# A change to a kernel

A Trainium2 kernel in raw Bass. Each change is traced through the code before it is run; then its result is given, and at the end why.

## The inputs

From the reference program:

~~~python
D_MODEL = 1024
BATCH = 1
SEQ = 1024
DEPTH = 2
N_MIXERS = 2
ROPE_THETA = 500000.0
NORM_EPS = 1e-6
Q_BLOCK = 128
MLA_HEADS = 16
MLA_Q_LORA = 384
MLA_KV_LORA = 256
MLA_NOPE = 64
MLA_ROPE = 32
MLA_V = 64
MLA_QK = MLA_NOPE + MLA_ROPE
MLA_DOWN = MLA_Q_LORA + MLA_KV_LORA + MLA_ROPE
DIFF_HEADS = 8
DIFF_HEAD_DIM = 64
DIFF_V = 2 * DIFF_HEAD_DIM
DIFF_ROPE = DIFF_HEAD_DIM // 4
DIFF_QK_WIDTH = DIFF_HEADS * 2 * DIFF_HEAD_DIM
DIFF_V_WIDTH = DIFF_HEADS * DIFF_V
DIFF_QKV = 2 * DIFF_QK_WIDTH + DIFF_V_WIDTH
D_FF = 2816
CONV_WIDTH = 3
N_MLA_LAYERS = (DEPTH + N_MIXERS - 1) // N_MIXERS
N_DIFF_LAYERS = DEPTH // N_MIXERS
kernel_name = 'hybrid_mla_diffattn_convffn_encoder'
_drawn_inputs = setup_inputs
def setup_inputs(seed: int = 0) -> dict:
    key = jax.random.key(seed)
    ks = jax.random.split(key, 24)
    f32 = jnp.float32
    def dense(k, lead, fan_in, fan_out):
        return jax.random.normal(k, lead + (fan_in, fan_out), f32) * fan_in ** -0.5
    def gain(k, shape):
        return 1.0 + 0.02 * jax.random.normal(k, shape, f32)
    na, nb = (N_MLA_LAYERS,), (N_DIFF_LAYERS,)
    return {
        'x': jax.random.normal(ks[0], (BATCH, SEQ, D_MODEL), f32),
        'positions': jnp.broadcast_to(jnp.arange(SEQ, dtype=jnp.int32), (BATCH, SEQ)),
        'attn_norm_g': gain(ks[1], (DEPTH, D_MODEL)),
        'ffn_norm_g': gain(ks[2], (DEPTH, D_MODEL)),
        'final_norm_g': gain(ks[3], (D_MODEL,)),
        'mla_w_down': dense(ks[4], na, D_MODEL, MLA_DOWN),
        'mla_q_norm_g': gain(ks[5], na + (MLA_Q_LORA,)),
        'mla_kv_norm_g': gain(ks[6], na + (MLA_KV_LORA,)),
        'mla_w_uq': dense(ks[7], na, MLA_Q_LORA, MLA_HEADS * MLA_QK),
        'mla_w_ukv': dense(ks[8], na, MLA_KV_LORA, MLA_HEADS * (MLA_NOPE + MLA_V)),
        'mla_w_o': dense(ks[9], na, MLA_HEADS * MLA_V, D_MODEL),
        'diff_w_qkv': dense(ks[10], nb, D_MODEL, DIFF_QKV),
        'diff_lam_q1': 0.1 * jax.random.normal(ks[11], nb + (DIFF_HEAD_DIM,), f32),
        'diff_lam_k1': 0.1 * jax.random.normal(ks[12], nb + (DIFF_HEAD_DIM,), f32),
        'diff_lam_q2': 0.1 * jax.random.normal(ks[13], nb + (DIFF_HEAD_DIM,), f32),
        'diff_lam_k2': 0.1 * jax.random.normal(ks[14], nb + (DIFF_HEAD_DIM,), f32),
        'diff_w_o': dense(ks[15], nb, DIFF_V_WIDTH, D_MODEL),
        'ffn_w_up': dense(ks[16], (DEPTH,), D_MODEL, 2 * D_FF),
        'ffn_conv_w': jax.random.normal(ks[17], (DEPTH, CONV_WIDTH, 2 * D_FF), f32) * CONV_WIDTH ** -0.5,
        'ffn_conv_b': 0.02 * jax.random.normal(ks[18], (DEPTH, 2 * D_FF), f32),
        'ffn_w_down': dense(ks[19], (DEPTH,), D_FF, D_MODEL),
    }
def setup_inputs(seed=0):
    import zlib
    import numpy as np
    out = dict(_drawn_inputs(seed))
    spreads = {}
    factors = {'final_norm_g': 26.928,
     'mla_q_norm_g': 8.0,
     'mla_kv_norm_g': 8.0,
     'diff_lam_k2': 146.992,
     'ffn_norm_g': 8.0,
     'diff_lam_q1': 14.074,
     'diff_lam_k1': 38.126,
     'diff_lam_q2': 25.392,
     'ffn_conv_b': 8.0,
     'diff_w_qkv': 3.197,
     'diff_w_o': 3.214}
    for name, (base, spread) in spreads.items():
        noise = np.random.default_rng([zlib.crc32(name.encode()), seed]).standard_normal(out[name].shape)
        drawn = base * np.exp(spread * noise) if base else spread * noise
        out[name] = __import__('jax').numpy.asarray(drawn.astype(out[name].dtype))
    for name, factor in factors.items():
        out[name] = (out[name] * factor).astype(out[name].dtype)
    return out
~~~

## The kernel

This version passes the check below. Parts that the changes do not touch are left out, as marked.

~~~python
import math
from contextlib import ExitStack
import numpy as np
import concourse.bass as bass
from concourse import mybir
F32 = mybir.dt.float32
F32R = mybir.dt.float32r
I32 = mybir.dt.int32
ACT = mybir.ActivationFunctionType
ALU = mybir.AluOpType
AX_X = mybir.AxisListType.X
P = 128
D_MODEL = 1024
SEQ = 1024
HALF = 512
KT = D_MODEL // P
# ... lines 17 to 24 left out
MLA_SCALE = MLA_QK ** -0.5
# ... lines 26 to 32 left out
FT = D_FF // P
# ... lines 34 to 37 left out
V_CONV_W = V_CKV_G + CKV
# ... lines 39 to 60 left out
C_IDENT, C_PAIR, C_ROPE = 0, P, 2 * P
# ... lines 62 to 75 left out
def flat(ap):
    return ap.rearrange("p a n -> p (a n)")
def by_half(buf, first=0):
    return lambda k, half: buf[:, first + k, half * HALF:(half + 1) * HALF]
class Norm:
    def __init__(self, sem, tag, n, width, stat, per_tile=False):
        self.n, self.width, self.stat, self.per_tile = n, width, stat, per_tile
        self.steps = [(k, h) for k in range(n) for h in range(2)] if per_tile else \
# ... lines 84 to 87 left out
        self.rstd_ready, self.spread = sem(tag + "_rstd_ready"), sem(tag + "_rstd_spread")
        self.scaled_ready, self.hi_ready = sem(tag + "_scaled_ready"), sem(tag + "_hi_ready")
# ... lines 90 to 93 left out
    def scale_in(self, x, gain, hi, lo, scaled, psum_rstd, x_ready=None):
        self.x, self.gain, self.hi, self.lo = x, gain, hi, lo
# ... lines 96 to 98 left out
    def lo_count(self, k, half):
        done = self.steps[:self.step_no(k, half) + 1]
        return sum(1 for q, _ in done if q % 2 == k % 2)
    def scaled_part(self, k, half):
        return self.scaled[k % len(self.scaled)][:, half * HALF:(half + 1) * HALF]
    def stat_cols(self, k):
        return self.stat[:, QT * k:QT * (k + 1)] if self.per_tile else self.stat[:, 0:QT]
# ... lines 106 to 117 left out
def norm_act(act, nm, between=None):
    for i, (k, half) in enumerate(nm.steps):
# ... lines 120 to 141 left out
def norm_scale(dve, nm, k, half):
    cols = slice(half * HALF, (half + 1) * HALF)
    dve.wait_ge(nm.spread, (2 * k if nm.per_tile else 0) + half + 1)
    if nm.x_ready:
        nm.x_ready(dve, k)
    last = k - len(nm.scaled)
    if nm.hi is not None and last >= 0:
        dve.wait_ge(nm.hi_ready, nm.step_no(last, half) + 1)
        dve.wait_ge(nm.lo_odd if last % 2 else nm.lo_even, nm.lo_count(last, half))
    rstd = nm.psum_rstd[k % len(nm.psum_rstd)]
    dve.scalar_tensor_tensor(nm.scaled_part(k, half), nm.x(k)[:, cols], nm.gain(k), rstd[:, cols],
                             ALU.mult, ALU.mult).then_inc(nm.scaled_ready, 1)
def norm_dve(dve, nm):
    late = None
    for k, half in nm.steps:
        norm_scale(dve, nm, k, half)
        if late:
            norm_low(dve, nm, *late, nm.lo_odd)
        late = (k, half) if nm.hi is not None and k % 2 else None
    if late:
        norm_low(dve, nm, *late, nm.lo_odd)
def norm_pool(pool, nm, between=None):
    for i, (k, half) in enumerate(nm.steps):
# ... lines 165 to 168 left out
def norm_sum(pe, nm, ones, added=None):
    pe.wait_ge(nm.sq_added, nm.n if added is None else added)
    for t in range(QT):
        mm = pe.matmul(nm.psum_sum[:, t:t + 1], nm.acc[:, t * P:(t + 1) * P], ones[:, 0:1],
                       start=(t == 0), stop=(t == QT - 1), skip_group_check=True)
# ... lines 174 to 177 left out
    for i, (squares, half, ready, count) in enumerate(parts):
# ... lines 179 to 183 left out
def norm_spread(pe, nm, ident):
    pe.wait_ge(nm.rstd_ready, 1)
    for k in range(nm.n if nm.per_tile else 1):
        if nm.per_tile:
            need(pe, nm.scaled_ready, 2 * (k - 1))
        out = nm.psum_rstd[k % len(nm.psum_rstd)]
        for t in range(QT):
            mm = pe.matmul(out[:, t * P:(t + 1) * P], nm.stat_cols(k)[:, t:t + 1].to_broadcast([P, P]),
                           ident, start=(t % 4 == 0), stop=(t % 4 == 3), skip_group_check=True)
            if t % 4 == 3:
                mm.then_inc(nm.spread, 1)
# ... lines 195 to 197 left out
        self.nm, self.x, self.hh, self.hl, self.gain = nm, x, hh, hl, gain
# ... lines 199 to 230 left out
    def __init__(self, sem, tag, space, used=None, count=lambda n: n, total=0):
# ... lines 232 to 234 left out
        self.used, self.count = used or sem(tag + "_used"), count
# ... lines 236 to 239 left out
        self.slots, self.sources = slots, sources
# ... lines 241 to 257 left out
def split_high(act, w, n, used=None):
# ... lines 259 to 277 left out
        self.steps = 0
        self.table_done, self.filled = sem(tag + "_table_done"), sem(tag + "_filled")
def rope_step(dve, r, ins):
    r.steps += 1
    ins.then_inc(r.chain, 1)
    dve.wait_ge(r.chain, r.steps)
# ... lines 284 to 304 left out
def rope_sines(act, r, cst, tables, which):
    sign = cst[:, C_ROPE + 3:C_ROPE + 4]
    for i in which:
        table, to, rows = tables[i]
        act.activation(table[to, :], r.ang[rows, :], ACT.Sin, scale=sign[rows, :]).then_inc(r.table_done, 1)
def rope_tables(latent_table, diff_tables):
    parts = [(latent_table, slice(64, P), slice(64, P))]
    for rows, table in ((slice(0, 32), diff_tables[0]), (slice(32, 64), diff_tables[1])):
        parts += [(table, slice(q, q + 32), rows) for q in (0, 64)]
    return parts
def project_phase(nc, tag, x, hh, hl, w_dram, cst, ones, attn_dram, outputs, x_dram, spill_dram, nm, out_norm, slots,
                  ahead):
    with ExitStack() as c:
        def sb(name, shape, dt):
            return c.enter_context(nc.sbuf_tensor(tag + name, shape, dt))
        def sem(name):
            return nc.alloc_semaphore(name=tag + name)
        o_raw = sb("o_raw", [P, KT, SEQ], F32) if outputs is None else outputs
        x_loaded, x_spilled = sem("x_loaded"), sem("x_spilled")
        o_loaded = [sem(f"o_loaded{k}") for k in range(KT)] if outputs is None else None
# ... lines 325 to 333 left out
        slots = slots + [WeightSlot(sem, "third", third)]
# ... lines 335 to 338 left out
        normed = nm is not None
        if normed:
            scaled = [nc.alloc_sbuf_tensor_at(f"{tag}scaled{i}", [P, SEQ], F32, offset=RAW_AT + 4 * SEQ * i)
                      for i in range(3)]
            rstd = c.enter_context(nc.psum_tensor(tag + "rstd", [P, SEQ], F32))
            nm.scale_in(lambda k: o_raw[:, k, :], lambda k: 1.0 - LAM_INIT,
                        by_half(hh), by_half(hl), [q[:] for q in scaled],
                        [rstd[:], total[:]], x_ready=lambda e, k: e.wait_ge(o_loaded[k], 16))
        block = c.enter_context(nc.Block())
        @block.sync
        def _(sp):
            if outputs is None:
                for k in range(KT):
                    sp.dma_start(o_raw[:, k, :], attn_dram[k]).then_inc(o_loaded[k], 16)
            sp.dma_start(slots[2].raw[:], w_dram[2]).then_inc(slots[2].loaded, 16)
            sp.dma_start(x[:], x_dram).then_inc(x_loaded, 16)
            def spill(m):
                sp.wait_ge(out_added, KT + 1 if m == KT - 1 else m + 1)
                sp.dma_start(spill_dram[:, m, :], x[:, m, :]).then_inc(x_spilled, 16)
            for m in range(3, KT):
                load_weight(sp, slots[m % 3], m // 3, w_dram[m])
                if m >= 5:
                    spill(m - 5)
            ahead.load(sp, slots)
            for m in range(KT - 5, KT):
                spill(m)
            sp.wait_ge(x_spilled, 16 * KT)
        @block.scalar
        def _(act):
            if normed:
                norm_act(act, nm)
            else:
                for k in range(KT):
                    act.activation(hh[:, k, 0:HALF], o_raw[:, k, 0:HALF], ACT.Copy).then_inc(o_hi, 1)
                for k in range(KT):
                    act.activation(hh[:, k, HALF:SEQ], o_raw[:, k, HALF:SEQ], ACT.Copy).then_inc(o_hi, 1)
            act.activation(warm[:], ones[:, 0:1], ACT.Sqrt)
            def square(m):
                act.wait_ge(out_added, m + 1)
                act.activation(sq[m % 2][:], out_norm.x(m), ACT.Square).then_inc(out_norm.sq_ready, 1)
            def split(m):
                split_high(act, slots[m % 3], m // 3)
            split(2)
            split(3)
            square(0)
            split(4)
            for m in range(5, KT):
                square(m - 4)
                split(m)
            for m in range(KT - 4, KT - 1):
                square(m)
            ahead.split_high(act, slots)
            for half in range(2):
                cols = slice(half * HALF, (half + 1) * HALF)
                act.wait_ge(out_added, KT + half)
                act.activation(sq[1][:, cols], out_norm.x(KT - 1)[:, cols], ACT.Square).then_inc(out_norm.sq_ready, 1)
            norm_root(act, out_norm)
        @block.gpsimd
        def _(pool):
            if normed:
                norm_pool(pool, nm)
            pool.memset(sq_acc[:], 0.0).then_inc(out_norm.sq_added, 1)
            for m in range(2, KT):
                split_low(pool, slots[m % 3], m // 3)
            ahead.split_low(pool)
        @block.vector
        def _(dve):
            if normed:
                norm_dve(dve, nm)
            else:
                for half in range(2):
                    for k in range(KT):
                        cols = slice(half * HALF, (half + 1) * HALF)
                        dve.wait_ge(o_hi, KT * half + k + 1)
                        dve.tensor_tensor(hl[:, k, cols], o_raw[:, k, cols], hh[:, k, cols].bitcast(F32),
                                          ALU.subtract).then_inc(o_lo, 1)
            dve.wait_ge(x_loaded, 16)
            def add(m):
                dve.wait_ge(slots[m % 3].used, m // 3 + 1)
                dve.tensor_tensor(x[:, m, :], x[:, m, :], acc[m % 2][:], ALU.add).then_inc(out_added, 1)
            def add_last(half):
                cols = slice(half * HALF, (half + 1) * HALF)
                if half == 0:
                    dve.wait_ge(left_ready, 1)
                else:
                    dve.wait_ge(slots[(KT - 1) % 3].used, (KT - 1) // 3 + 1)
                xm = x[:, KT - 1, cols]
                dve.tensor_tensor(xm, xm, acc[1][:, cols], ALU.add).then_inc(out_added, 1)
            def add_square(m, cols=slice(0, SEQ)):
                dve.wait_ge(out_norm.sq_ready, m + 1)
                dve.wait_ge(out_norm.sq_added, m + 1)
                dve.tensor_tensor(sq_acc[:, cols], sq_acc[:, cols], sq[m % 2][:, cols], ALU.add) \
                   .then_inc(out_norm.sq_added, 1)
            for m in range(2):
                add(m)
            for m in range(2, KT - 1):
                add_square(m - 2)
                add(m)
            for m in range(KT - 3, KT - 1):
                add_square(m)
            add_last(0)
            add_square(KT - 1, slice(0, HALF))
            add_last(1)
            norm_mean(dve, out_norm)
            norm_rstd(dve, out_norm)
        @block.tensor
        def _(pe):
            ident = cst[:, C_IDENT:C_IDENT + P]
            if normed:
                norm_spread(pe, nm, ident)
            def column(m, half, k):
                w, cols = slots[m % 3], slice(half * HALF, (half + 1) * HALF)
                return three_passes(pe, acc[m % 2][:, cols], w.hi[:, k, :], w.lo[:, k, :], hh[:, k, cols], hl[:, k, cols],
                                    k == 0, k == KT - 1)
# ... lines 453 to 467 stand in the diff
                for half in range(2):
                    for k in range(KT):
                        mm = column(m, half, k)
                    if m == KT - 1 and half == 0:
                        mm.then_inc(left_ready, 1)
                mm.then_inc(slots[m % 3].used, 1)
            first_units()
            for m in range(2, KT):
                unit(m)
            norm_sum_halves(pe, out_norm, ones, KT, KT + 1)
class LastUse:
    def __init__(self, hi_done, lo_done, total, used, count):
        self.hi_done, self.lo_done, self.total, self.used, self.count = hi_done, lo_done, total, used, count
# ... lines 481 to 499 left out
class UpBlocks:
    def __init__(self, nc, layer, spaces):
        def at(name, shape, dt, offset):
            return nc.alloc_sbuf_tensor_at(f"up{layer}_{name}", shape, dt, offset=offset)
        def sem(name):
            return nc.alloc_semaphore(name=f"up{layer}_{name}")
# ... lines 506 to 511 left out
        first, second = slice(0, 4), slice(4, 8)
# ... lines 513 to 520 left out
        first, second = slice(0, 4), slice(4, 8)
# ... lines 522 to 525 left out
def add_sums(pool, w, p, par, loaded):
    pool.wait_ge(w.raw_loaded[par], loaded)
    pool.tensor_tensor(w.block_raw(par, "S1"), w.block_raw(par, "A21"), w.block_raw(par, "A22"),
                       ALU.add).then_inc(w.summed, 1)
# ... lines 530 to 535 left out
def block_high(act, w, p, par, name):
    act.activation(w.hi[name], w.block_raw(par, name), ACT.Copy).then_inc(w.hi_done, 1)
# ... lines 538 to 541 left out
class UpAhead:
# ... lines 543 to 551 left out
    def split_high(self, act, old):
# ... lines 553 to 556 left out
        act.wait_ge(old[0].used, old[0].count(old[0].total))
# ... lines 558 to 564 left out
def ffn_phase(nc, layer, x, x_out, x_dram, y_dram, up_dram, down_dram, vecs, cst, ones, nm, out_norm, unscaled, blocks, spaces,
              ahead):
    tag = f"ffn{layer}_"
    with ExitStack() as c:
        def at(name, shape, dt, offset):
            return nc.alloc_sbuf_tensor_at(tag + name, shape, dt, offset=offset)
        def sem(name):
            return nc.alloc_semaphore(name=tag + name)
# ... lines 573 to 665 left out
        block = c.enter_context(nc.Block())
        @block.sync
        def _(sp):
# ... lines 669 to 726 left out
        def _(act):
# ... lines 728 to 738 left out
            def centre(s, q, par):
                act.activation(conv[:, s, :], value if s else gate(par), ACT.Identity,
                               bias=vec(V_CONV_B + 2 * FT * layer, s, q),
                               scale=vec(V_CONV_W + 2 * FT * (3 * layer + 1), s, q)).then_inc(centre_done[s], 1)
# ... lines 743 to 812 left out
            def step(g, s, m):
# ... lines 814 to 839 left out
        def _(pool):
# ... lines 841 to 875 left out
            def step(g, s, m):
# ... lines 877 to 899 left out
        def _(dve):
# ... lines 901 to 1077 left out
def mla_down_phase(nc, x, hh, hl, down_dram, x_dram, pos_dram, vecs_dram, consts_dram, table_dram, vecs, cst, ones, lat, table,
                   raw, factor, acc, nkv, value, slots, ahead):
    tag = "mdn_"
    with ExitStack() as c:
# ... lines 1082 to 1085 left out
        def psum(name, cols):
            return c.enter_context(nc.psum_tensor(tag + name, [P, cols], F32))
# ... lines 1088 to 1092 left out
        slots = slots + [WeightSlot(sem, "third", third)]
# ... lines 1094 to 1099 left out
        rstd = psum("rstd", SEQ)
        total_cols = total[:, 0:QT]
        nm = Norm(sem, "mn", KT, D_MODEL, stat[0])
# ... lines 1103 to 1112 left out
        nm.psum_rstd = [rstd[:]]
        UNIT_USE = ((0, 0), (1, 0), (2, 0), (1, 1), (0, 1), (1, 2))
        def gain(k):
            return vecs[:, V_ATTN_G + k:V_ATTN_G + k + 1]
        block = c.enter_context(nc.Block())
        @block.sync
        def _(sp):
            def load_x(k):
                sp.dma_start(x[:, k, :], x_dram[:, k, :]).then_inc(x_loaded[k], 16)
            load_weight(sp, slots[0], 0, down_dram[0])
            sp.dma_start(vecs[:], vecs_dram).then_inc(vecs_loaded, 16)
            load_x(0)
            load_weight(sp, slots[1], 0, down_dram[1])
            for k in range(1, KT):
                load_x(k)
            sp.dma_start(cst[:], consts_dram).then_inc(consts_loaded, 16)
            for m in range(2, MLA_UNITS - 1):
                load_weight(sp, slots[UNIT_USE[m][0]], UNIT_USE[m][1], down_dram[m])
            sp.wait_ge(x_lo, KT)
            sp.wait_ge(nm.sq_ready, KT)
            sp.dma_start(r.pos, pos_dram.partition_broadcast(P)).then_inc(pos_loaded, 16)
            sp.wait_ge(slots[2].used, 1)
            value.load(sp)
            m = MLA_UNITS - 1
            load_weight(sp, slots[UNIT_USE[m][0]], UNIT_USE[m][1], down_dram[m])
            ahead.load(sp, [slots[0]] * 3)
            sp.wait_ge(r.table_done, 5)
            for i in range(2):
                sp.dma_start(table_dram[i], tables[i]).then_inc(tables_stored, 16)
            sp.wait_ge(tables_stored, 32)
        @block.scalar
        def _(act):
# ... lines 1145 to 1195 left out
        def _(pool):
            def unit_low(m):
                split_low(pool, slots[UNIT_USE[m][0]], UNIT_USE[m][1])
            unit_low(0)
            for m in range(2, 5):
                unit_low(m)
            pool.wait_ge(x_lo, KT)
            pool.wait_ge(nm.sq_ready, KT)
            rope_pool(pool, r, table, tables)
            for k in (0, 2):
                norm_low(pool, nq, k, 0, nq.lo_even)
            ahead.split_low(pool)
            for k in (0, 2):
                norm_low(pool, nq, k, 1, nq.lo_even)
            norm_low(pool, nkv, 0, 0, nkv.lo_even)
        @block.vector
        def _(dve):
# ... lines 1213 to 1261 left out
        def _(pe):
            ident = cst[:, C_IDENT:C_IDENT + P]
            def column(m, half, k):
                w, cols = slots[UNIT_USE[m][0]], slice(half * HALF, (half + 1) * HALF)
                return three_passes(pe, acc[m % 2][:, cols], w.hi[:, k, :], w.lo[:, k, :], hh[:, k, cols],
                                    hl[:, k, cols], k == 0, k == KT - 1)
# ... lines 1268 to 1303 left out
class ValueWeights:
    def __init__(self, nc, source):
        def sem(name):
            return nc.alloc_semaphore(name="values_" + name)
# ... lines 1308 to 1320 left out
def mla_attention_phase(nc, lat, table, q_dram, key_dram, cst, outputs, s_ps, factor, nkv, value, wq, wk, proj_ready, ahead):
    tag = "mat_"
    LAG_T, LAG_V = 2, 5
# ... lines 1324 to 1328 left out
    with ExitStack() as c:
        def sb(name, shape, dt):
            return c.enter_context(nc.sbuf_tensor(tag + name, shape, dt))
        def sem(name):
            return nc.alloc_semaphore(name=tag + name)
        def psum(name, cols):
            return c.enter_context(nc.psum_tensor(tag + name, [P, cols], F32))
# ... lines 1336 to 1343 left out
        o_part = sb("o_part", [P, 2 * P], F32)
# ... lines 1345 to 1350 left out
        o_ps, proj_ps = psum("o", HALF), psum("proj", HALF)
# ... lines 1352 to 1354 left out
        turned, pt_hi_done, pt_lo_done, o_ready, o_part_done, o_added = [
# ... lines 1356 to 1360 left out
        v_hi_done, v_lo_done, odd_key_hi, odd_key_lo = [
            sem(n) for n in ("v_hi_done", "v_lo_done", "odd_key_hi", "odd_key_lo")]
# ... lines 1363 to 1384 left out
        def pair_of(h, parity):
            return (h - parity) // 2
        block = c.enter_context(nc.Block())
        @block.sync
        def _(sp):
            def load(w, n, source, tile):
                load_weight(sp, w, n, source[bass.ds(tile, 1)].rearrange("a p k m -> (a p) k m"))
            with sp.Fori(1, MLA_HEADS // 2) as i:
                load(wq[0], i, q_dram, 2 * i)
                load(wk, i, key_dram, i)
                load(wq[1], i, q_dram, 2 * i + 1)
            for w in (wk, wq[1]):
                sp.wait_ge(w.hi_done, MLA_HEADS // 2)
                sp.wait_ge(w.lo_done, MLA_HEADS // 2)
            ahead.load(sp, (wq[0], None))
        @block.scalar
        def _(act):
# ... lines 1402 to 1405 left out
            def take_k(h, half):
# ... lines 1407 to 1410 left out
                act.activation(k32[0:64, cols], proj_ps[64:P, :], ACT.Copy).then_inc(proj_act, 1)
            def take_odd_key(h):
                need(act, scores_ready, HT * h)
                act.wait_ge(proj_act, h + 2)
                act.activation(lat.key_hi[1][0:64, :], k32[0:64, :], ACT.Copy).then_inc(odd_key_hi, 1)
            def take_v(h, parity):
# ... lines 1417 to 1419 left out
                act.activation(v[parity][:, :, MLA_V:2 * MLA_V], head_values(h, parity), ACT.Copy).then_inc(v_hi_done, 1)
            def turn_back(n, t, pair):
# ... lines 1422 to 1424 left out
                for half in range(2):
                    act.wait_ge(turned, 2 * n + (half + 1))
                    act.activation(pt[:, 4 * half:4 * half + 4, (t % 2) * P:(t % 2 + 1) * P],
                                   turn_ps[half][:].rearrange("p (k m) -> p k m", m=P),
                                   ACT.Copy).then_inc(pt_hi_done, 1)
            def take_o(p):
                act.wait_ge(o_ready, p + 1)
                act.activation(o_part[0:64, :], o_ps[64:P, 0:2 * P], ACT.Copy).then_inc(o_part_done, 1)
# ... lines 1433 to 1436 left out
            def slot(h, parity, t, n, first, scores, more):
                if not (first and t < LAG_T) and (scores or t < LAG_T):
                    turn_back(n - LAG_T, (t - LAG_T) % HT, 4 * h + (t - LAG_T) // 2)
                if scores:
# ... lines 1441 to 1443 left out
                    act.activation(probs[t % 4][:], s_ps[t % 2][:], ACT.Exp, bias=shift[:, col:col + 1],
                                   scale=MLA_SCALE, accum_out=row_sum[:, col:col + 1]).then_inc(exp_done, 1)
# ... lines 1446 to 1467 left out
            def values_out(j):
                act.wait_ge(values_ready, j + 1)
                act.activation(*value_tiles(j), ACT.Copy).then_inc(values_act, 1)
            def shared_key_high():
                act.wait_ge(key_summed, 1)
                for b in range(2):
                    act.activation(lat.key_hi[b][64:P, :], s_ps[1][64:P, :], ACT.Copy).then_inc(key_hi, 1)
# ... lines 1475 to 1490 left out
            for t in range(LAG_V - 1):
                slot(MLA_HEADS, 0, t, HT * MLA_HEADS + t, False, False, False)
        @block.gpsimd
        def _(pool):
# ... lines 1495 to 1499 left out
            def head(h, parity, first, last):
                for t in range(HT):
# ... lines 1502 to 1506 left out
                    pool.tensor_tensor(passed[:], inv_sum[:, col:col + 1], inv_sum[:, col:col + 1],
                                       ALU.mult).then_inc(passed_on, 1)
                    pool.tensor_scalar(probs[t % 4][:], probs[t % 4][:], inv_sum[:, col:col + 1], 1.0,
                                       ALU.mult, ALU.mult).then_inc(probs_scaled, 1)
# ... lines 1511 to 1526 left out
            def low_v(h, parity):
                pool.wait_ge(v_hi_done, h + 1)
                pool.tensor_tensor(v[parity][:, :, 2 * MLA_V:3 * MLA_V], head_values(h, parity),
                                   v[parity][:, :, MLA_V:2 * MLA_V].bitcast(F32), ALU.subtract).then_inc(v_lo_done, 1)
# ... lines 1531 to 1537 left out
        @block.vector
        def _(dve):
            def take_q(h, parity, half):
                dve.wait_ge(proj_ready, use_q(h, parity, half) + 1)
                need(dve, q_lo_done, 2 * h + half)
                dve.tensor_tensor(q32[:], proj_ps[:], table[:, half * HALF:(half + 1) * HALF],
                                  ALU.mult).then_inc(proj_taken, 1)
            def take_k(h, half):
                cols = slice(half * HALF, (half + 1) * HALF)
                dve.wait_ge(proj_act, h + (half + 1))
# ... lines 1548 to 1553 stand in the diff
                    dve.wait_ge(scores_ready, n + 1)
                    dve.tensor_reduce(row_max[:, col:col + 1], s_ps[t % 2][:], AX_X, ALU.max,
                                      negate=True).then_inc(max_ready, 1)
                    dve.wait_ge(max_ready, n + 1)
                    dve.tensor_scalar(shift[:, col:col + 1], row_max[:, col:col + 1], MLA_SCALE, None,
                                      ALU.mult).then_inc(shift_ready, 1)
                if not (first and t == 0) and (scores or t == 0):
                    col = (parity * HT + t - 1) % (2 * HT)
                    dve.wait_ge(exp_done, n)
                    dve.reciprocal(inv_sum[:, col:col + 1], row_sum[:, col:col + 1]).then_inc(inv_ready, 1)
                if not (first and t < LAG_T) and (scores or t < LAG_T):
                    m, tm = n - LAG_T, (t - LAG_T) % HT
                    b = (tm // 2) % 2
                    for half in range(2):
                        dve.wait_ge(pt_hi_done, 2 * m + (half + 1))
# ... lines 1569 to 1586 stand in the diff
                    take_k(h + 1, K_SLOTS.index(t))
            def head(h, parity, first, last):
                for t in range(HT):
                    slot(h, parity, t, HT * h + t, first, True, not last)
            def values_out(j):
                dve.wait_ge(values_ready, j + 1)
                dve.tensor_copy(*value_tiles(j)).then_inc(values_dve, 1)
# ... lines 1594 to 1598 left out
            for k in range(CKV):
                norm_scale(dve, nkv, k, 1)
            take_q(0, 0, 0)
            norm_low(dve, nkv, 1, 1, nkv.lo_odd)
            dve.tensor_tensor(k32[:], s_ps[1][:], table[:], ALU.mult).then_inc(key_turned, 1)
            dve.wait_ge(key_turned, 1)
            dve.tensor_tensor(k32[:], k32[:], factor[:], ALU.mult).then_inc(key_turned, 1)
# ... lines 1606 to 1618 left out
            for t in range(LAG_V - 1):
                slot(MLA_HEADS, 0, t, HT * MLA_HEADS + t, False, False, False)
        @block.tensor
        def _(pe):
# ... lines 1623 to 1637 left out
            def slot(h, parity, t, n, first, scores, more):
                if scores:
                    q0 = t * P
# ... lines 1641 to 1651 left out
                    for half in range(2):
                        cols = slice(half * HALF, (half + 1) * HALF)
                        mm = three_passes(pe, s_ps[t % 2][:, cols], q_hi[parity][:, q0:q0 + P],
                                          q_lo[parity][:, q0:q0 + P], lat.key_hi[parity][:, cols],
                                          lat.key_lo[parity][:, cols], True, True)
                    mm.then_inc(scores_ready, 1)
                if not (first and t < LAG_T) and (scores or t < LAG_T):
# ... lines 1659 to 1663 left out
                    for half in range(2):
                        need(pe, pt_lo_done, 2 * m + (half - 1))
                        for k in range(4):
                            key = (4 * half + k) * P
                            mm = pe.transpose(turn_ps[half][:, k * P:(k + 1) * P],
                                              probs[tm % 4][:, key:key + P], cst[:, C_IDENT:C_IDENT + P])
                        mm.then_inc(turned, 1)
                if t % 2 == 1 and not (first and t < LAG_V):
# ... lines 1672 to 1674 left out
                    if t == LAG_V:
                        pe.wait_ge(v_lo_done, h + 1)
# ... lines 1677 to 1736 left out
def latent_attention(nc, space, weight_spaces, x_dram, pos_dram, vecs_dram, consts_dram, down_dram, q_dram, key_dram, value_dram, table_dram,
                     vecs, cst, ones, ahead):
    def sem(name):
        return nc.alloc_semaphore(name=name)
    slots = [WeightSlot(sem, f"mdn_w{i}", weight_spaces[i], total=(2, 3)[i]) for i in range(2)]
# ... lines 1742 to 1746 left out
    with ExitStack() as c:
        def sb(name, shape, dt):
            return c.enter_context(nc.sbuf_tensor(name, shape, dt))
# ... lines 1750 to 1754 left out
        with nc.sbuf_tensor("mdn_hh", [P, KT, SEQ], F32R) as hh, nc.sbuf_tensor("mdn_hl", [P, KT, SEQ], F32R) as hl:
# ... lines 1756 to 1761 left out
def diff_attention_phase(nc, x, hh, hl, w_dram, table_dram, lam_dram, x_dram, attn_dram, vecs, cst, ones, nm, unscaled, pending,
                         o_norm, slots, proj_ready, ahead):
    tag = "dif_"
    LAG_V = 5
    HT = QT
    with ExitStack() as c:
        def sb(name, shape, dt):
            return c.enter_context(nc.sbuf_tensor(tag + name, shape, dt))
        def sem(name):
            return nc.alloc_semaphore(name=tag + name)
        def psum(name, cols):
            return c.enter_context(nc.psum_tensor(tag + name, [P, cols], F32))
# ... lines 1774 to 1791 left out
        through = sb("through", [P, 1], F32)
# ... lines 1793 to 1797 left out
        o_ps, proj_ps = psum("o", HALF), psum("proj", HALF)
# ... lines 1799 to 1804 left out
        (proj_taken, v_hi_done, shuffled, cos_done, sine_done, rotated_ready, rot_hi, q_lo_done, k_lo_done) = [
            sem(n) for n in ("proj_taken", "v_hi_done", "shuffled", "cos_done", "sine_done",
                             "rotated", "rot_hi", "q_lo_done", "k_lo_done")]
# ... lines 1808 to 1812 left out
        nm.acc, nm.psum_sum, nm.psum_rstd = unscaled.total, s_ps[1][:, 0:QT], [s_ps[1][:]]
# ... lines 1814 to 1862 left out
        block = c.enter_context(nc.Block())
        @block.sync
        def _(sp):
            def load(w, n, h, part):
                load_weight(sp, w, n, w_dram[bass.ds(3 * h + part, 1)].rearrange("a p k m -> (a p) k m"))
            def store(h):
                sp.wait_ge(o_taken, 4 * h + 4)
                sp.dma_start(attn_dram[bass.ds(h, 1)].rearrange("a p t -> (a p) t"), o_out[:]) \
                  .then_inc(o_stored, 16)
            sp.dma_start(first_v.raw, w_dram[2]).then_inc(first_v.loaded, 16)
            for i in range(2):
                sp.dma_start((cosine, sine)[i][:], table_dram[i]).then_inc(tables_loaded, 16)
            for i in range(4):
                sp.dma_start(lam[:, i], lam_dram[i].partition_broadcast(P)).then_inc(lam_loaded, 16)
            load(wkv, 1, 1, 1)
            load(wq, 1, 1, 0)
            sp.wait_ge(unscaled.last_added, 2)
            sp.dma_start(x_dram, x[:]).then_inc(x_stored, 16)
            load(wkv, 2, 1, 2)
            load(wq, 2, 2, 0)
            load(wkv, 3, 2, 1)
            with sp.Fori(1, DIFF_HEADS - 2) as h:
                load(wkv, 2 * h + 2, h + 1, 2)
                load(wq, h + 2, h + 2, 0)
                store(h - 1)
                load(wkv, 2 * h + 3, h + 2, 1)
            last = DIFF_HEADS - 1
            load(wkv, 2 * last, last, 2)
            for h in (last - 2, last - 1):
                store(h)
            ahead.load(sp, slots)
            store(last)
            sp.wait_ge(o_stored, 16 * DIFF_HEADS)
            sp.wait_ge(x_stored, 16)
        @block.scalar
        def _(act):
# ... lines 1899 to 1914 left out
            def high_parts(h, parity, use):
                act.wait_ge(rotated_ready, turn_no(h, use))
                cols = slice(HALF, SEQ) if use in SECOND else slice(0, HALF)
                for m in range(2):
                    rows = slice(64 * m, 64 * m + 64)
# ... lines 1920 to 1928 left out
            def slot(h, parity, t, n, first, scores, more):
# ... lines 1930 to 1944 left out
                if t % 2 == 1 and not (first and t < LAG_V):
                    p, q0 = 4 * h + (t - LAG_V) // 2, ((t - LAG_V) // 2) % 4 * 2 * P
# ... lines 1947 to 1992 left out
            for half in range(2):
                cols = slice(half * HALF, (half + 1) * HALF)
                act.wait_ge(unscaled.last_added, half + 1)
                act.activation(hh[:, KT - 1, cols], x[:, KT - 1, cols], ACT.Copy,
                               scale=unscaled.gain(KT - 1)).then_inc(unscaled.last_hi, 1)
# ... lines 1998 to 2021 left out
        def _(pool):
# ... lines 2023 to 2027 left out
            def low_q(h, use):
                pool.wait_ge(rot_hi, turn_no(h, use))
                cols = slice(HALF, SEQ) if use == Q1 else slice(0, HALF)
                for m in range(2):
                    rows = slice(64 * m, 64 * m + 64)
# ... lines 2033 to 2079 left out
        def _(dve):
# ... lines 2081 to 2097 left out
            def low_key(h, parity, use):
                dve.wait_ge(rot_hi, turn_no(h, use))
                cols = slice(HALF, SEQ) if use == K1 else slice(0, HALF)
                for m in range(2):
                    rows, other = slice(64 * m, 64 * m + 64), slice(64 - 64 * m, 128 - 64 * m)
# ... lines 2103 to 2119 left out
            def slot(h, parity, t, n, first, scores, more):
# ... lines 2121 to 2124 left out
                if scores:
# ... lines 2126 to 2142 left out
                    dve.scalar_tensor_tensor(p0[b][:], p1[b][:], ratio[:, b:b + 1], p0[b][:],
                                             ALU.mult, ALU.add).then_inc(mixed, 1)
# ... lines 2145 to 2168 left out
            def late_lows(half):
                cols = slice(half * HALF, (half + 1) * HALF)
                for k in range(unscaled.EARLY_LOWS, KT):
                    if k == KT - 1:
                        dve.wait_ge(unscaled.last_hi, half + 1)
                    dve.scalar_tensor_tensor(hl[:, k, cols], x[:, k, cols], unscaled.gain(k), hh[:, k, cols].bitcast(F32),
                                             ALU.mult, ALU.subtract).then_inc(unscaled.late_lo, 1)
# ... lines 2176 to 2181 left out
            def scale_tables(half):
                cols = slice(half * HALF, (half + 1) * HALF)
                for table, scaled in ((cosine, cosine_scaled), (sine, sine_scaled)):
                    dve.tensor_tensor(table[:, cols], table[:, cols], factor[:, cols], ALU.mult).then_inc(scaled, 1)
            dve.wait_ge(lam_loaded, 64)
            dve.tensor_tensor(lam_prod, lam[:, 0:4:2, :], lam[:, 1:4:2, :], ALU.mult).then_inc(lam_step, 1)
            dve.wait_ge(lam_step, 1)
            dve.tensor_reduce(lam_dot[:], lam_prod, AX_X, ALU.add).then_inc(lam_step, 1)
            def by_cosine_here(use):
# ... lines 2191 to 2193 left out
                dve.tensor_tensor(by_cos[:], plain[ROT[use]][:], cosine[:, half], ALU.mult).then_inc(cos_done, 1)
# ... lines 2195 to 2219 left out
        def _(pe):
# ... lines 2221 to 2245 left out
            def sum_head(h):
                pe.wait_ge(o_norm.sq_ready, h)
                for t in range(QT):
                    mm = pe.matmul(o_sum[:, t:t + 1], o_sq[:, t * P:(t + 1) * P], ones[:, 0:1],
                                   start=(t == 0), stop=(t == QT - 1), skip_group_check=True)
                mm.then_inc(o_norm.sq_summed, 1)
            def values(h, parity, t):
                p, b = 4 * h + (t - LAG_V) // 2, ((t - LAG_V) // 2) % 2
                pe.wait_ge(pt_lo_done, 4 * p + 4)
                if t == LAG_V:
# ... lines 2256 to 2258 left out
                for k in range(QT):
                    tile = v_tile(k, parity if t >= LAG_V else 1 - parity)
                    mm = three_passes(pe, o_ps[:, 0:2 * P], v_hi[:, tile, :], v_lo[:, tile, :],
                                      pt_hi[b][:, k, :], pt_lo[b][:, k, :], k == 0, k == QT - 1)
                mm.then_inc(o_ready, 1)
            def slot(h, parity, t, n, first, scores, more):
                if scores:
# ... lines 2266 to 2274 left out
                    for half in range(2):
                        cols = slice(half * HALF, (half + 1) * HALF)
                        for m in range(2):
                            rows = slice(64 * m, 64 * m + 64)
                            pe.matmul(s_ps[m][:, cols], q_lo[rows, queries], key[parity][rows, m, cols],
# ... lines 2280 to 2290 left out
                if t % 2 == 1 and not (first and t < LAG_V):
                    values(h, parity, t)
                if not (first and t == 0) and (scores or t == 0):
                    pe.wait_ge(mixed, n)
                    for half in range(2):
                        need(pe, pt_lo_done, 2 * n + (half - 3))
                        for k in range(4):
                            k0 = (4 * half + k) * P
                            mm = pe.transpose(turn_ps[half][:, k * P:(k + 1) * P],
                                              p0[(t - 1) % 2][:, k0:k0 + P], cst[:, C_IDENT:C_IDENT + P])
# ... lines 2301 to 2319 left out
            project(0, Q0, wq, 0, lambda: norm_sum(pe, nm, ones, KT - 1), KT - 2)
            project(0, K1, wkv, 0, lambda: norm_spread(pe, nm, cst[:, C_IDENT:C_IDENT + P]), 1)
            project(0, V0, first_v, 0)
            project(0, V1, first_v, 0)
            every_slot(pe, slot)
            sum_head(DIFF_HEADS)
def final_norm_phase(nc, x, out_dram, vecs, cst, nm):
    tag = "fin_"
# ... lines 2328 to 2347 stand in the diff
def encoder_trunk(nc, x, pos, vecs_in, consts_in, mla_down, mla_q, mla_keys, mla_values, mla_o, up0, down0, diff_qkv,
                  lam, diff_o, up1, down1, out):
    diff_dram = nc.dram_tensor("diff_outputs", (KT, P, SEQ), F32, kind="Internal").ap()
    x_spill = nc.dram_tensor("x_spill", (P, KT, SEQ), F32, kind="Internal").ap()
    y_dram = nc.dram_tensor("ffn_products", (FT, P, SEQ), F32, kind="Internal").ap()
    table_dram = nc.dram_tensor("rope_tables", (2, P, SEQ), F32, kind="Internal").ap()
    with ExitStack() as c:
        def sb(name, shape, dt):
            return c.enter_context(nc.sbuf_tensor(name, shape, dt))
        vecs, cst, ones = sb("vecs", [P, V_COLS], F32), sb("cst", [P, C_COLS], F32), sb("ones", [P, 1], F32)
        spaces = [weight_space(sb, f"weights{i}") for i in range(2)]
        def slots(tag, totals, used=None, counts=(lambda n: n, lambda n: n)):
            return [WeightSlot(lambda n: nc.alloc_semaphore(name=n), f"{tag}_w{i}", spaces[i], used, counts[i],
# ... lines 2361 to 2363 left out
        heads_space = heads_scope.enter_context(nc.sbuf_tensor("heads", [P, KT, SEQ], F32, side="right"))
# ... lines 2365 to 2368 left out
        def norm(name, width=D_MODEL, per_tile=False):
            stat = sb(name + "_stat", [P, QT * KT if per_tile else QT], F32)
            return Norm(lambda n: nc.alloc_semaphore(name=n), name, KT, width, stat, per_tile)
# ... lines 2372 to 2376 left out
        qkv_done = nc.alloc_semaphore(name="diff_proj_ready")
# ... lines 2378 to 2387 left out
        with nc.sbuf_tensor("x_first", [P, KT, SEQ], F32) as x_first:
            unscaled = Unscaled(diff_norm, lambda n: nc.alloc_semaphore(name=n), x_first, hh, hl,
# ... lines 2390 to 2415 left out
    both = np.r_[rope, rope[swap_halves(MLA_ROPE)]]
# ... lines 2417 to 2423 left out
def constants():
    c = np.zeros((P, C_COLS), np.float32)
    c[:, C_IDENT:C_IDENT + P] = np.eye(P)
# ... lines 2427 to 2480 left out
~~~

## The check

Each version is built for the chip and then run in the instruction-level simulator with its race detector on. The run must end, and the outputs must be finite and agree with the reference within bounds. A version can fail by a data race, a semaphore race, a deadlock, NaN or inf, wrong values, a read of memory that it has not written, or a refusal by the build. The simulator fills memory that was never written with NaN and refuses most reads of bytes that still belong to an earlier tile.

## Change 1, to the kernel above

~~~diff
--- before.py
+++ after.py
@@ -453,15 +453,22 @@
             def first_units():
                 for s in range(2):
                     wait_weight(pe, slots[s], 0)
-                for k, half in (nm.steps if normed else [(k, half) for half in range(2) for k in range(KT)]):
+                steps = nm.steps if normed else [(k, half) for half in range(2) for k in range(KT)]
+                def parts_ready(k, half):
                     if normed:
                         norm_wait(pe, nm, k, half)
                     else:
                         pe.wait_ge(o_lo, KT * half + k + 1)
+                for k, half in steps[:-2]:
+                    parts_ready(k, half)
                     for s in range(2):
+                        column(s, half, k)
+                for k, half in steps[-2:]:
+                    parts_ready(k, half)
+                for s in range(2):
+                    for k, half in steps[-2:]:
                         mm = column(s, half, k)
-                        if (k, half) == (KT - 1, 1):
-                            mm.then_inc(slots[s].used, 1)
+                    mm.then_inc(slots[s].used, 1)
             def unit(m):
                 wait_weight(pe, slots[m % 3], m // 3)
                 pe.wait_ge(out_added, m - 1)
@@ -1548,6 +1555,15 @@
                 dve.tensor_tensor(lat.key_lo[0][0:64, cols], proj_ps[0:64, :],
                                   lat.key_hi[0][0:64, cols].bitcast(F32), ALU.subtract) \
                    .then_inc(proj_taken, 1)
+            def add_output(h, parity, t):
+                p = 4 * h + (t - LAG_V) // 2
+                rows = 64 * (parity if t >= LAG_V else 1 - parity)
+                q0 = ((t - LAG_V) // 2) % 4 * 2 * P
+                tile = pair_of(h, parity) - (t < LAG_V and parity == 0)
+                dve.wait_ge(o_part_done, p + 1)
+                out = flat(outputs[:, bass.ds(tile, 1), q0:q0 + 2 * P])
+                dve.tensor_tensor(out[rows:rows + 64, :], o_ps[0:64, 0:2 * P],
+                                  o_part[0:64, :], ALU.add).then_inc(o_added, 1)
             def slot(h, parity, t, n, first, scores, more):
                 if scores:
                     col = parity * HT + t
@@ -1569,18 +1585,12 @@
                         part = (slice(None), slice(4 * half, 4 * half + 4), slice((tm % 2) * P, (tm % 2 + 1) * P))
                         dve.tensor_tensor(pt_lo[b][part], turn_ps[half][:].rearrange("p (k m) -> p k m", m=P),
                                           pt_hi[b][part].bitcast(F32), ALU.subtract).then_inc(pt_lo_done, 1)
-                if t % 2 == 1 and not (first and t < LAG_V):
-                    p = 4 * h + (t - LAG_V) // 2
-                    rows = 64 * (parity if t >= LAG_V else 1 - parity)
-                    q0 = ((t - LAG_V) // 2) % 4 * 2 * P
-                    tile = pair_of(h, parity) - (t < LAG_V and parity == 0)
-                    dve.wait_ge(o_part_done, p + 1)
-                    if parity == 0 and t == LAG_V:
-                        dve.wait_ge(v_hi_done, h + 2)
-                        dve.wait_ge(v_lo_done, h + 2)
-                    out = flat(outputs[:, bass.ds(tile, 1), q0:q0 + 2 * P])
-                    dve.tensor_tensor(out[rows:rows + 64, :], o_ps[0:64, 0:2 * P],
-                                      o_part[0:64, :], ALU.add).then_inc(o_added, 1)
+                if t % 2 == 1 and not (first and t < LAG_V) and not (parity == 0 and t == LAG_V):
+                    add_output(h, parity, t)
+                if parity == 0 and t == LAG_V + 1:
+                    dve.wait_ge(v_hi_done, h + 2)
+                    dve.wait_ge(v_lo_done, h + 2)
+                    add_output(h, parity, LAG_V)
                 if scores and more and t in Q_SLOTS[parity]:
                     take_q(h + 1, 1 - parity, Q_SLOTS[parity].index(t))
                 if scores and more and parity == 1 and t in K_SLOTS:
@@ -2328,20 +2338,45 @@
     with ExitStack() as c:
         staging = nc.alloc_sbuf_tensor_at(tag + "staging", [P, KT, SEQ], F32, offset=X_IN_AT)
         rstd = c.enter_context(nc.psum_tensor(tag + "rstd", [P, SEQ], F32))
-        stored = nc.alloc_semaphore(name=tag + "stored")
+        stored, gained, copied, pool_scaled = [nc.alloc_semaphore(name=tag + n)
+                                               for n in ("stored", "gained", "copied", "pool_scaled")]
+        rstd_copy = x[:, KT - 1, :]
+        by_pool = [(KT - 1, 0), (KT - 2, 0), (KT - 1, 1), (KT - 2, 1), (KT - 3, 1)]
+        by_dve = [s for s in nm.steps if s not in by_pool]
         nm.scale_in(lambda k: x[:, k, :], lambda k: vecs[:, V_FINAL_G + k:V_FINAL_G + k + 1], None, None,
                     [staging[:, k, :] for k in range(KT)], [rstd[:]])
         block = c.enter_context(nc.Block())
         @block.sync
         def _(sp):
-            for i, (k, half) in enumerate(nm.steps):
+            def store(k, half, done, count):
                 cols = slice(half * HALF, (half + 1) * HALF)
-                sp.wait_ge(nm.scaled_ready, i + 1)
+                sp.wait_ge(done, count)
                 sp.dma_start(out_dram[:, k, cols], staging[:, k, cols]).then_inc(stored, 16)
+            for i, step in enumerate(by_dve):
+                store(*step, nm.scaled_ready, i + 1)
+                if i % 2 == 1:
+                    store(*by_pool[i // 2], pool_scaled, i // 2 + 1)
             sp.wait_ge(stored, 16 * len(nm.steps))
+        @block.scalar
+        def _(act):
+            for i, (k, half) in enumerate(by_pool):
+                cols = slice(half * HALF, (half + 1) * HALF)
+                act.activation(staging[:, k, cols], x[:, k, cols], ACT.Copy, scale=nm.gain(k)).then_inc(gained, 1)
+                if i in (1, len(by_pool) - 1):
+                    act.wait_ge(nm.spread, half + 1)
+                    act.activation(rstd_copy[:, cols], rstd[:, cols], ACT.Copy).then_inc(copied, 1)
+        @block.gpsimd
+        def _(pool):
+            for i, (k, half) in enumerate(by_pool):
+                cols = slice(half * HALF, (half + 1) * HALF)
+                pool.wait_ge(gained, i + 1)
+                pool.wait_ge(copied, half + 1)
+                pool.tensor_tensor(staging[:, k, cols], staging[:, k, cols], rstd_copy[:, cols], ALU.mult) \
+                    .then_inc(pool_scaled, 1)
         @block.vector
         def _(dve):
-            norm_dve(dve, nm)
+            for k, half in by_dve:
+                norm_scale(dve, nm, k, half)
         @block.tensor
         def _(pe):
             norm_spread(pe, nm, cst[:, C_IDENT:C_IDENT + P])
~~~

### Trace

1. The diff, hunk by hunk.
 - `first_units`: the last two steps of units 0 and 1 are regrouped by unit. It touches `acc[0]`, `acc[1]`, `slots[0].used` and `slots[1].used`.
 - Latent attention, vector queue: the output addition becomes `add_output`. For parity 0 the one belonging to t=5 moves to t=6, together with the `v_hi_done` and `v_lo_done` waits. It touches `o_ps`, `o_part`, `outputs` and `o_added`.
 - Final norm: 5 of 16 half tiles go to ScalarE plus GpSimd. New are `gained`, `copied`, `pool_scaled` and `rstd_copy` (over `x[:, 7, :]`). The stores are reordered.

2. Hunk 1, loops by hand. Without a norm, steps run (0,0)..(7,0),(0,1)..(7,1), so the last two are (6,1) and (7,1). The first 14 trips issue `column(0,..)` then `column(1,..)` as before. Then o_lo is waited to 15 and 16, and unit 0 takes (6,1),(7,1), followed by unit 1. If the normed steps are tile by tile, the last two are (7,0),(7,1). In both orders each half still starts at k=0 and stops at k=7, once each.

3. Does `mm.then_inc(slots[s].used, 1)` fire once per unit, on its last matmul? The increment stands after the inner loop, so `mm` is the second column's last matmul. The Trainium skill on TensorE says matmuls complete in program order, so unit 0's 16 columns have landed when used reaches 1.

4. Used of slot 0 now comes while unit 1 still writes `acc[1]`. `add(0)` reads `acc[0]`, another tensor of two banks, and increments `out_added`. `square(0)` then writes `sq[0]`. By then the vector queue is past its hi/lo work, and both parts waits on PE were met before that column, so the inputs are split. The units from 2 on run beside such additions and squares already. The parts waits moved ahead of unit 0's last columns depend on ACT, Pool and DVE splitting, and none of the printed splitting waits on these columns. No cycle appears.

5. Hunk 2, which additions happen? For parity 0 in a middle head: t=1 and t=3 call `add_output(h, 0, t)`, t=5 is skipped, t=6 calls it with LAG_V, and t=7 calls it normally. The p values are 4h-2, 4h-1, 4h, 4h+1, the same order as before. Parity 1 is unchanged. In the first head t=1 and 3 are skipped, while t=6 still runs. The tail runs t=0..3 with parity 0, so it never reaches 5 or 6 and owes nothing.

6. Can the delay to t=6 lock the queues? Before reaching it DVE waits `scores_ready` n+1 for t=6, `exp_done` n, `pt_hi_done`, all fed by PE and ACT work of slots up to 6. PE's next `values` is in slot 7, after the slot-6 scores and transposes. Were that group to wait for `o_added` 4h+1, the addition in DVE slot 6 supplies it without needing slot 7. The unseen PE lines 1672 to 1674 do not change this order for printed waits.

7. Is the protection of `outputs` kept? The waits to h+2 guard the pair's value data, read by `head_values`, before output rows go in. They still stand directly before the pair's first output write, p=4h. At h=14 the target is 16, the number of heads. They are met no later than before relative to the writers, so they are weaker on progress. `o_part` is rewritten only by `take_o(p+1)` after `o_ready`, which follows the next values group; that group starts in slot 7.

8. Hunk 3, counts. by_dve has half 0: k=0..5 and half 1: k=0..4, 11 steps. The sync queue stores at i=0..10 with `scaled_ready` i+1, and after i=1,3,5,7,9 stores by_pool[0..4] with `pool_scaled` 1..5. Total 16 stores, matching the final wait of 256. No wait on `scaled_ready` in `norm_spread` applies outside per_tile, and this norm supplies a single `rstd`.

9. Who writes `rstd_copy` before Pool reads it? ACT: i=0 reads x[7] half 0, i=1 reads x[6] half 0, then waits spread 1 and copies into x[7] half 0. i=2 reads x[7] half 1, i=3, i=4, then waits spread 2 and copies half 1. Pool's first two steps wait `copied` 1 and the last three wait 2. No DVE step has k=7. The read of x[7] precedes its overwrite on the strict FIFO ScalarE queue, two instructions earlier for half 0 and three for half 1. `gained` i+1 covers staging before Pool multiplies in place.

10. ACT reads x at the block start with no semaphore. In `project_phase` ACT likewise reads `outputs`, which DVE wrote in the previous block, at once; the block boundary must order it. The copy over x[7] additionally comes after spread, hence after all squares.

11. Operands: GpSimd touches only SBUF; ACT uses a [P,1] fp32 scale with Copy, of the form used for `unscaled.gain`. The fp32 order of the product stays the same: x times gain, then times `rstd`.

12. PSUM: ACT's copy reads `rstd[:, 0:512]` when spread reaches 1, and so does DVE's step (0,0). Nothing orders them, same bank, all quadrants. The Trainium skill's PSUM page says read against read on one bank and quadrant also raises a collision on silicon. Both are reads, so no byte changes hands; whether the simulator's detector counts two reads as a bank conflict is not shown. As a data race in the ordinary sense it needs a writer, and PE's writes to each half precede spread. PE writing bank 1 beside reads of bank 0 is a different bank.

13. Weighing: hunks 1 and 2 close on matmul order and the kept waits. The riskiest access is ACT's `rstd` copy beside DVE's reads; spread orders both after the writer, which closes the data hazard but leaves a possible read-read bank conflict. The forecast is a pass, with that conflict as the main alternative.

Verdict before the run: it passes the check (chance of passing: 66 in 100).

### Result

The version failed with a data race.

~~~text
PsumBankConflict: PSUM bank conflict (core 0): Activation READ(fin_rstd) and the earlier DVE READ(fin_rstd) both use PSUM bank 0, partitions 0-31, and nothing orders them: the earlier instruction is DVE instruction #2447 and engine Activation is only synchronized with DVE instructions through #2441.
Prior Instruction I-17831 : DVE TensorScalarPtr wait:S[final_norm_rstd_spread]>=1 out=[dt.float32@fin_staging_17753_set+5120:[[8192, 128], [1, 512]]] in=[dt.float32@x_second_set+5120:[[8192, 128], [1, 512]], dt.float32@vecs_set+37:[[397, 128], [1, 1]], dt.float32@fin_rstd_set:[[1024, 128], [1, 512]]] op0=AluOpType.mult reverse0=False op1=AluOpType.mult reverse1=False apply_transpose=False is_tensor_scalar_addr=False is_scalar_tensor_tensor=True is_tensor_tensor_scan=False negate_second_output=False  update:S[final_norm_scaled_ready]++1
Current Instruction I-17795 : ACT Activation wait:S[final_norm_rstd_spread]>=1 out=[dt.float32@x_second_set+7168:[[8192, 128], [1, 512]]] in=[dt.float32@fin_rstd_set:[[1024, 128], [1, 512]], 0, 1, 0] func=ActivationFunctionType.Copy  update:S[fin_copied]++1
~~~

## Trying a fix

Step 12 found it: Activation's copy, I-17795, and DVE's I-17831 (#2447, k=5 of half 0) both waited only for spread 1 and read bank 0 of `fin_rstd`. DVE must wait for `copied` 1; half 1 needs `copied` 2.

~~~diff
--- before.py
+++ after.py
@@ -2377,4 +2377,5 @@
         def _(dve):
             for k, half in by_dve:
+                dve.wait_ge(copied, half + 1)
                 norm_scale(dve, nm, k, half)
         @block.tensor
~~~

Each half's copy now precedes every DVE read of its bank, and PE's writes precede the copy through spread. ScalarE's copies wait only for spread and never for DVE, so no cycle appears. The second increment of `copied` follows the first on one queue, so a wait for 1 is safe. What remains is a fault that the stop at I-17795 hid, in the copy over `x[:, 7, :]` or in GpSimd's products; both look ordered. Chance of passing: 88 in 100.

The patched version failed with a data race.

~~~text
RaceCondition: Single-core race (core 0)
WRITE(x_second) without proper synchronization with prior op READ(x_second) which is Activation instruction #1822, but this WRITE is only synchronized with Activation instructions through #1821.
Prior Instruction I-17792 : ACT Activation out=[dt.float32@fin_staging_17753_set+7168:[[8192, 128], [1, 512]]] in=[dt.float32@x_second_set+7168:[[8192, 128], [1, 512]], 0, dt.float32@vecs_set+39:[[397, 128], [1, 1]], 0] func=ActivationFunctionType.Copy  update:S[fin_gained]++1
Current Instruction I-17795 : ACT Activation wait:S[final_norm_rstd_spread]>=1 out=[dt.float32@x_second_set+7168:[[8192, 128], [1, 512]]] in=[dt.float32@fin_rstd_set:[[1024, 128], [1, 512]], 0, 1, 0] func=ActivationFunctionType.Copy  update:S[fin_copied]++1
~~~

### A second try, on top of the first

The bank conflict is gone: I-17795 now passes the place where it was refused and meets a fault that the first one hid. It overwrites x[7] half 0 (`x_second_set+7168`), which I-17792, ScalarE's i=0 activation and its #1822, reads. The message says the write is synchronized with Activation only through #1821, one too few. Step 9 took queue order as enough, but the race detector wants a wait here, even within one engine. The change's line `rstd_copy = x[:, KT - 1, :]` set it off. The second copy repeats the slip: it overwrites x[7] half 1, read at i=2. The read of i=0 raises `gained` to 1 and that of i=2 to 3, and the copies stand after i=1 and i=4. Waiting for `gained` i + 1, thus 2 and 5, covers both.

~~~diff
--- before.py
+++ after.py
@@ -2364,4 +2364,5 @@
                 act.activation(staging[:, k, cols], x[:, k, cols], ACT.Copy, scale=nm.gain(k)).then_inc(gained, 1)
                 if i in (1, len(by_pool) - 1):
+                    act.wait_ge(gained, i + 1)
                     act.wait_ge(nm.spread, half + 1)
                     act.activation(rstd_copy[:, cols], rstd[:, cols], ACT.Copy).then_inc(copied, 1)
~~~

The waits for 2 and 5 count only activations already issued on the same queue, none of which waits for DVE or GpSimd, so they cannot lock. They order the reads of i=0 and i=2 before the two copies. DVE never touches k=7 here, and GpSimd reads each half of the copy after `copied`. A further fault could still hide in GpSimd's in-place product or the reordered stores; their counts of 5 and 11 agree. Chance of passing: 90 in 100.

The patched version passed the check.

The pass confirms that the two added wait lines satisfy the check; the patched version was not run on a chip. Together the two patches remove both reported faults and keep the split of the work. For the second fault, nothing printed shows that a chip would overwrite `x[:, 7, :]` before the earlier activation on the same FIFO queue had read it, so the last patch is shown only to satisfy the check. The first patch gives up the overlap of VectorE's steps in a half with ScalarE's `rstd` copy for that half. Waiting for `gained` 1 and 3 would cover the two reads. The first forecast's "both look ordered" was false for the copy over `x[:, 7, :]`.

## Why change 1 failed

The bank rule stands in the Trainium skill's PSUM page: two engines on one bank and quadrant collide, reads against reads included. A wait on the same producer releases both readers and orders neither. Before the change VectorE alone read `rstd` in this block, and nothing wrote `x` there.

By the same page a chip would be harmed whenever the reads overlap: a ScalarE read with a VectorE read raised the collision error on 20 of 20 executes, and colliding readers mostly get wrong data.

The second fault has its own rule, which the run after the first try bears out: the race detector wants a compute instruction's overwrite ordered by a wait or an explicit drain after an earlier compute instruction's read of the same bytes, even when both are ScalarE activations. `then_inc(gained, 1)` stood on the reads, but until the last patch only GpSimd waited for it.

The trace in hindsight. Step 12 found the pair, cited the page's read-against-read rule, and then set it aside: "As a data race in the ordinary sense it needs a writer". The check reported this PSUM bank conflict between two reads as a data race, so no writer was needed. The two waits on `nm.spread` and the shared `rstd` showed the case; step 13 still forecast a pass.

Step 9 closed the overwrite of `x[:, KT - 1, :]` on the "strict FIFO ScalarE queue". For the check that was not enough: once the bank conflict was gone, this gap alone failed the version. The step had the two reads in the right places, so it only lacked the question of which wait covers them.

Step 12's "Both are reads, so no byte changes hands" is false by the page it cites, where colliding readers mostly get wrong data; step 13's "closes the data hazard" rests on the same error. Step 4 stands: `add(0)` reads `acc[0]` while unit 1 still writes `acc[1]`, which is harmless because they are separate tensors; the patched version keeps that hunk and passes.

To carry over. When work on a PSUM result is split between ScalarE and VectorE, check that their accesses to one bank and quadrant are ordered with each other, reads included; a shared wait on the producing matmul does not order them. When an engine's compute instruction overwrites bytes that an earlier one of the same engine read, look for a wait that covers that read, or an explicit drain, as well, since the check does not take queue order for one.
